# A change to a kernel

A Trainium2 kernel in raw Bass. Each change is traced through the code before it is run; then its result is given, and at the end why.

## The inputs

From the reference program:

~~~python
D_MODEL = 1024
BATCH = 1
SEQ = 256
DEPTH = 1
HEAD_DIM = 64
N_BRANCH = 4
BRANCH_WIDTH = D_MODEL // 2
SWA_HEADS = BRANCH_WIDTH // HEAD_DIM
SWA_KV_HEADS = SWA_HEADS // 4
SWA_WINDOW = 128
SWA_BLOCK = 128
CONV_CH = BRANCH_WIDTH
CONV_WIDTH = 31
FOX_HEADS = BRANCH_WIDTH // HEAD_DIM
FOX_QBLOCK = 128
FOX_FGATE_BIAS = 3.0
MOBA_HEADS = BRANCH_WIDTH // HEAD_DIM
MOBA_BLOCK = 256
MOBA_TOPK = 3
MOBA_QCHUNK = 128
D_FF = 2816
FFN_CONV_WIDTH = 3
REL_BUCKETS = 32
REL_MAX_DIST = 128
N_BIAS_HEADS = SWA_HEADS + MOBA_HEADS
EPS = 1e-6
NEG = -1e30
IN_SIZES = (
    SWA_HEADS * HEAD_DIM, SWA_KV_HEADS * HEAD_DIM, SWA_KV_HEADS * HEAD_DIM,
    2 * CONV_CH,
    FOX_HEADS * HEAD_DIM, FOX_HEADS * HEAD_DIM, FOX_HEADS * HEAD_DIM, FOX_HEADS,
    MOBA_HEADS * HEAD_DIM, MOBA_HEADS * HEAD_DIM, MOBA_HEADS * HEAD_DIM,
    N_BRANCH * D_MODEL,
)
D_IN = sum(IN_SIZES)
IN_SPLITS = tuple(int(s) for s in np.cumsum(IN_SIZES)[:-1])
CHUNK = 64
Q_BLOCK = 128
X_HEADS = 4
def setup_inputs(seed=0):
    out = dict(first_inputs(seed))
    for name, value in second_inputs(seed + 1).items():
        if name != "x":
            out[name + "_2"] = value
    return out
def setup_inputs(seed=0):
    import zlib
    import numpy as np
    out = dict(_drawn_inputs(seed))
    spreads = {}
    factors = {'sinks': 3.907,
     'lambda_k2_2': 3.256,
     'xattn_norm_g_2': 5.12,
     'mem_norm_g_2': 5.295,
     'b_gu_2': 47.185,
     'b_down_2': 54.216,
     'final_norm_g_2': 7.928,
     'ffn_norm_g_2': 6.332,
     'b_router_2': 8.0}
    for name, (base, spread) in spreads.items():
        noise = np.random.default_rng([zlib.crc32(name.encode()), seed]).standard_normal(out[name].shape)
        drawn = base * np.exp(spread * noise) if base else spread * noise
        out[name] = __import__('jax').numpy.asarray(drawn.astype(out[name].dtype))
    for name, factor in factors.items():
        out[name] = (out[name] * factor).astype(out[name].dtype)
    return out
~~~

## The kernel

This version passes the check below. Parts that the changes do not touch are left out, as marked.

~~~python
import math
from contextlib import ExitStack
import concourse.bass as bass
import numpy as np
from concourse import mybir
F32 = mybir.dt.float32
F32R = mybir.dt.float32r
I32 = mybir.dt.int32
ALU = mybir.AluOpType
ACT = mybir.ActivationFunctionType
AX = mybir.AxisListType
P = 128
S = 256
TT = S // P
D = 1024
KT = D // P
BR = D // 2
BT = BR // P
HD = 64
SWA_H, KV_H = 8, 2
# ... lines 21 to 31 left out
ROT, THETA = 16, 500000.0
LAM_INIT = 0.8 - 0.6 * math.exp(-0.3 * 0)
X_H, X_HD = 4, 256
POOL_W = (2, 4, 8, 16)
# ... lines 36 to 41 stand in the diff
OFF, _at = {}, 0
for _n, _s in SIZES.items():
# ... lines 44 to 47 left out
HIGHS = 2
AREAS = 29480
SMALL = 1848
def shape_constants():
    i = np.arange(P)
    parts = {}
# ... lines 54 to 65 left out
    base = (np.float32(THETA) ** (-np.arange(0, ROT, 2, dtype=np.float32) / np.float32(ROT))).astype(np.float32)
    for p in range(P):
        if p % HD < ROT:
            freq[p, 0] = base[(p % HD) % half]
# ... lines 70 to 75 stand in the diff
    inv = np.zeros((P, 4 * 16))
    for g, w in enumerate(POOL_W):
        inv[:, g * 16:(g + 1) * 16] = 1.0 / np.minimum(np.arange(16) + 1, w)
# ... lines 79 to 91 left out
        parts[name] = e
    where, at = {}, 0
# ... lines 94 to 96 left out
    return np.concatenate([np.asarray(a, np.float32) for a in parts.values()], axis=1), where
# ... lines 98 to 110 left out
        self.handle, self.by, self.count, self.at = handle, by, 0, {}
    def step(self, *name):
        self.count += self.by
        if name:
            self.at[name] = self.count
        return self.handle, self.by
    def mark(self, *name):
        self.at[name] = self.count
    def last(self):
        return self, self.count
# ... lines 121 to 125 left out
    def wait_ge(self, done, value):
        if self.passed.get(done, 0) < value:
            self.passed[done] = value
            self.engine.wait_ge(done.handle, value)
class Banks:
    def __init__(self):
        self.of = {}
        self.fresh()
    def fresh(self):
        self.idle, self.until = list(range(8)), [[] for _ in range(8)]
    def take(self, q, name):
        b = self.idle.pop(0)
        for done, step in self.until[b]:
            q.wait_ge(*done[step])
        self.of[name] = b
    def give(self, name, *until):
        b = self.of[name]
        self.until[b] = until
        self.idle.append(b)
class Split:
    def __init__(self, hi, lo):
        self.hi, self.lo = hi, lo
    def __getitem__(self, where):
        return Split(self.hi[where], self.lo[where])
def tiles(ap, n):
    return ap.rearrange("p (n s) -> p n s", n=n)
def hybrid_moe_program(nc, a, out, const_cols):
    ctx = ExitStack()
    with ctx:
# ... lines 155 to 157 left out
        over_pe, over_act, over_dve = (Done(sem(n)) for n in ("over_pe_done", "over_act_done", "over_dve_done"))
        def load_sem(name):
# ... lines 160 to 167 stand in the diff
        def at(name, col, n, parts=P, dt=F32):
            return nc.alloc_sbuf_tensor_at(name, [parts, n], dt, offset=BASE + 4 * col)[:, :]
        def rounded(name, col, n):
            return at(name + "_r", col, n, dt=F32R)
        n_const = sum(w for _, w in const_cols.values())
        CONST, COLS = 0, -(-n_const // 8) * 8
        X = COLS + 4 * P
        H = X + KT * S
# ... lines 176 to 192 left out
        diag_dram = nc.dram_tensor("diag_dram", (BIAS_H, TOEP), F32).ap()
        banks = Banks()
        def bank(name):
            return bank_t[banks.of.get(name, 0)]
        sm_at = [SML]
        def small(name, n, parts=P, dt=F32):
# ... lines 199 to 202 left out
        def C(name, p0=0, p1=P):
            c, w = const_cols[name]
            return const_sb[p0:p1, c:c + w]
        ident, ones = C("ident"), C("ones")
        rows = [
            [("ln1_g", a["ln1_g"][0], 8), ("b_gate", a["b_gate"][0], 32), ("conv_b", a["conv_b"][0], 4),
             ("conv_ln_g", a["conv_ln_g"][0], 4), ("conv_ln_b", a["conv_ln_b"][0], 4), ("ln2_g", a["ln2_g"][0], 8),
             ("ffn_b", a["ffn_conv_b"][0], 44), ("final_g", a["final_g"], 8)],
            [("tap0", a["ffn_conv_w"][0, 0], 44), ("tap1", a["ffn_conv_w"][0, 1], 44),
             ("attn_g", a["attn_norm_g_2"][0], 8), ("xattn_g", a["xattn_norm_g_2"][0], 8),
# ... lines 213 to 246 left out
        GATE = YT + 16 * S
        gate = tiles(at("gate", GATE, 32 * S), 32)
        QKV = GATE + 32 * S
        free = [QKV]
        def area(name, n, parts=P):
            c = free[0]
            free[0] += n
            assert free[0] <= AR + AREAS, (name, free[0] - AR - AREAS)
            return at(name, c, n, parts)
# ... lines 256 to 279 left out
        free[0] = QKV
# ... lines 281 to 292 left out
        free[0] = QKV
# ... lines 294 to 298 left out
        free[0] = GATE
        up, uq, uk = (tiles(area(n, BT * S), BT) for n in ("up", "uq", "uk"))
# ... lines 301 to 307 left out
        two = [at(f"two{i}", AR + 2 * S + i * (16 + S), 16 + S) for i in range(2)]
        rot_tmp = [at(f"rot_tmp{i}", AR + (5 + i) * S, S) for i in range(4)]
        cq, co = memt, mix
# ... lines 311 to 333 stand in the diff
        iota2 = C("iota2")
        y_sb = at("y_sb", H, TT * D).rearrange("p (t d) -> p t d", t=TT)
        w_in, w_in2, w_ckv, w_up, w_down = a["w_in"][0], a["w_in_2"][0], a["w_ckv_2"][0], a["w_up"][0], a["w_down"][0]
        w_gu, w_dn = a["w_gu_2"][0], a["w_down_2"][0]
# ... lines 338 to 413 left out
        def full_of(name):
            return slot_f[slot_of.get(name, "ring0")]
        def parts_of(name):
            return Split(high_r[split_at[name] % HIGHS], slot_r[slot_of.get(name, "ring0")])
        def landed(name):
            return slot_in[slot_of.get(name, "ring0")][("unit", name)]
# ... lines 420 to 435 left out
        MEM_STEPS = ((0, 1), (2, 3), (4, 5), (6, 7), ())
# ... lines 437 to 442 stand in the diff
            return dscore[head] if m == 0 else dscore[DIFF_H + head % 2]
        def engines_of(n):
            return (pe, act, dve) if n < NE else (over_pe, over_act, over_dve)
        def sq_by(norm, i):
            return act if i % 2 or norm in ("mem_g", "final_g", "attn_g") else dve
        def tensor_program(e):
            q = Waits(e)
            def matmul(o, lhs, rhs, start, stop):
                return e.matmul(o, lhs, rhs, start=start, stop=stop, skip_group_check=True)
# ... lines 452 to 455 left out
            def turn(name, src, ready, by):
                for i in range(4):
# ... lines 458 to 460 left out
                    for j in range(2):
                        for t in range(TT):
                            last = e.transpose(b[:, j * S + t * P:j * S + (t + 1) * P],
# ... lines 464 to 681 left out
                w = Split(*(tiles(t, 2) for t in (parts_of(("down", i)).hi, parts_of(("down", i)).lo)))
# ... lines 683 to 808 left out
            q.wait_ge(*wrt_in["wrt"])
            for t in range(TT):
                for k in range(KT):
                    q.wait_ge(*dve["h", "ffn_g", k])
# ... lines 813 to 828 stand in the diff
            matmul(b[:, 0:NE], C("tri"), mask[:, 0, :], True, True)
            matmul(b[:, NE:2 * NE], C("tri"), mask[:, 1, :], True, False)
            matmul(b[:, NE:2 * NE], ones, mask[:, 0, :], False, True)
# ... lines 832 to 920 stand in the diff
                o = Waits(e, q.passed)
                o.wait_ge(*over_dve["table"])
                e.transpose(b_pick[0:NE, 0:P], tbl[:, 0:NE], ident)
                e.transpose(b_pick[0:NE, P:2 * P], tbl[:, NE:2 * NE], ident)
                e.transpose(b_pick[0:NE, 2 * P:3 * P], T_START, ident)
                e.transpose(b_pick[0:NE, 3 * P:4 * P], T_END, ident).then_inc(*over_pe.step("table"))
                o.wait_ge(*over_dve["owner"])
                for t in range(TT):
# ... lines 929 to 941 stand in the diff
            e.dma_start(const_sb[:, 0:4 * P], a["consts"][:, 0:4 * P]).then_inc(*first_in.step("first"))
# ... lines 943 to 952 left out
            def load(q, name, transfers, used_by):
                slot, until = idle.pop(0)
                if until == "block2" or until == "moe":
                    after_all(q, until)
                elif until:
                    q.wait_ge(*until[0][until[1]])
                slot_of[name] = slot
                for view, src in transfers:
                    e.dma_start(view(slot_f[slot]), src).then_inc(*slot_in[slot].step("unit", name))
                idle.append((slot, (used_by, name if isinstance(name, tuple) else (name,))))
            for name, transfers in units.items():
# ... lines 964 to 969 left out
                load(q, name, transfers, pe)
            for slot in ("high0", "high1"):
# ... lines 972 to 994 stand in the diff
                e.dma_start(outv[:, t, :], y_sb[:, t, :]).then_inc(*out_stored.step("out", t))
            q.wait_ge(*out_stored["out", 1])
        def gpsimd_program(e):
# ... lines 998 to 1067 left out
            for g, win in enumerate(POOL_W):
# ... lines 1069 to 1083 left out
                q.wait_ge(*pool.last())
                e.tensor_tensor(o, o, u, ALU.subtract).then_inc(*pool.step("pooled", g))
            pool.mark("xattn start")
            pool.mark("cross start")
# ... lines 1088 to 1096 stand in the diff
            def af(o, i, f, **k):
                return e.activation(o, i, f, **k)
# ... lines 1099 to 1110 left out
            def evac(name, dst, src, step, scale=None):
                q.wait_ge(*pe[step])
                if scale is None:
                    af(dst, src, ACT.Copy).then_inc(*act.step(*name))
                else:
                    af(dst, src, ACT.Copy, scale=scale).then_inc(*act.step(*name))
# ... lines 1117 to 1357 left out
            for two_heads in ((0, 1), (2, 3)):
# ... lines 1359 to 1372 left out
                for head in two_heads:
                    q.wait_ge(*dve["cheads", head])
                    af(mix_s.hi[:, 2 * head:2 * head + 2, :], co[:, 2 * head:2 * head + 2, :], ACT.Copy).then_inc(
                        *act.step("co hi", head))
            act.mark("ffn start")
            add_residual("co", "ffn_g")
# ... lines 1379 to 1423 stand in the diff
                    *act.step("out squares", t))
            for t in range(TT):
                q.wait_ge(*act["out squares", t])
                af(scal[:, 8 + t:9 + t], scal[:, 8 + t:9 + t], ACT.Sqrt, bias=eps_col[EPS2]).then_inc(*act.step("out root", t))
        def vector_program(e):
            q = Waits(e)
            split_done = [0]
            def tt(o, i, j, op):
                return e.tensor_tensor(o, i, j, op)
            def ts(o, i, s1, op1, s2=None, op2=None):
                if op2 is None:
                    return e.tensor_scalar(o, i, s1, None, op1)
                return e.tensor_scalar(o, i, s1, s2, op1, op2)
            def stt(o, i, s, j, op1, op2):
                return e.scalar_tensor_tensor(out=o, in0=i, scalar=s, in1=j, op0=op1, op1=op2)
            def own():
                q.wait_ge(*dve.last())
            def ahead(name, more=1):
                for u in split_order[split_done[0]:split_at[name] + more + 1]:
                    split_done[0] += 1
                    hi, full, lo = high_r[split_at[u] % HIGHS], full_of(u), parts_of(u).lo
# ... lines 1445 to 1450 left out
            def evac(name, dst, src, step):
                q.wait_ge(*pe[step])
                e.tensor_copy(dst, src).then_inc(*dve.step(*name))
# ... lines 1454 to 1489 left out
                e.tensor_copy(diag_sb[i], bank(f"diag{i}")[0:(SWA_H, MOBA_H)[i], 0:TOEP]).then_inc(*dve.step("diag", i))
# ... lines 1491 to 1815 left out
            def spread(c):
                return c.broadcast_to([P, TT, NE])
            per_token = scal[:, 0:3 * TT].rearrange("p (n t o) -> p n t o", n=3, o=1)
            left, total = per_token[:, 0, :, :], per_token[:, 2, :, :]
# ... lines 1820 to 1835 left out
            for t in range(TT):
                e.tensor_tensor_scan(tmp2[:, t, :], ones[:, 0:NE], tmp[:, t, :], 0.0, ALU.mult, ALU.add).then_inc(*dve.step())
            own()
            tt(tmp2, tmp2, spread(left), ALU.is_le).then_inc(*dve.step())
            own()
# ... lines 1841 to 1874 stand in the diff
                if n:
                    q.wait_ge(*engines_of(n - 1)[1]["tanh", n - 1])
                    q.wait_ge(*engines_of(n - 1)[0]["hT", n - 1])
                ts(ga, b_gate[:, :], LIMIT, ALU.min).then_inc(*mine.step("gate in", n))
                ts(upv, b_up[:, :], LIMIT, ALU.min, -LIMIT, ALU.max).then_inc(*mine.step("up in", n))
                q.wait_ge(*mine.last())
                stt(upv, upv, 1.0, ga, ALU.add, ALU.mult).then_inc(*mine.step())
# ... lines 1882 to 1895 stand in the diff
                def mine():
                    o.wait_ge(*over_dve.last())
# ... lines 1898 to 1918 left out
                e.tensor_copy(T_TURNED, b[0:NE, :]).then_inc(*over_dve.step())
                mine()
                ts(T_OWNER, iota2[0:NE, 0:OVER], T_TURNED[:, 384:385], ALU.is_lt).then_inc(*over_dve.step())
# ... lines 1922 to 1940 stand in the diff
                for c in range(2):
                    cs = slice(c * 512, (c + 1) * 512)
                    q.wait_ge(*act["x_tok", t, c])
                    tt(x_tok[:, t, cs], bank(("y", 2 * t + c))[:, :], x_tok[:, t, cs], ALU.add).then_inc(*dve.step("sum", t))
            q.wait_ge(*fg_in["fg"])
            for t in range(TT):
# ... lines 1947 to 1950 left out
                stt(y_sb[:, t, :], x_tok[:, t, :], r, fg_row, ALU.mult, ALU.mult).then_inc(*dve.step("out", t))
        for p, blank in ((tensor_program, pe), (sync_program, None), (gpsimd_program, pool), (scalar_program, act),
# ... lines 1953 to 1959 stand in the diff
        block = ctx.enter_context(nc.Block())
        @block.sync
        def _(e):
            sync_program(e)
        @block.gpsimd
        def _(e):
            gpsimd_program(e)
        @block.scalar
        def _(e):
            scalar_program(e)
        @block.tensor
        def _(e):
            tensor_program(e)
        @block.vector
        def _(e):
# ... lines 1975 to 1995 left out
~~~

## The check

Each version is built for the chip and then run in the instruction-level simulator with its race detector on. The run must end, and the outputs must be finite and agree with the reference within bounds. A version can fail by a data race, a semaphore race, a deadlock, NaN or inf, wrong values, a read of memory that it has not written, or a refusal by the build. The simulator fills memory that was never written with NaN and refuses most reads of bytes that still belong to an earlier tile.

## Change 1, to the kernel above

~~~diff
--- before.py
+++ after.py
@@ -36,6 +36,7 @@
 NE, TOPK = 32, 4
 ALPHA, LIMIT = 1.702, 7.0
 CAP = 64
+BATCH = 4
 OVER = S * TOPK // (CAP + 1)
 TOEP = 384
 SIZES = dict(qa=512, ka=128, va=128, ub=1024, qc=512, kc=512, vc=512, fc=8, qd=512, kd=512, vd=512, gz=4 * D)
@@ -70,6 +71,8 @@
     parts["freq"] = freq
     parts["iota2"] = np.tile(np.arange(CAP), (P, 2))
     parts["part"] = i[:, None]
+    parts["slot"] = i[:, None] % CAP
+    parts["owners"] = np.concatenate([(i[:, None] // 64 == c) & (i[:, None] % NE == np.arange(NE)) for c in range(2)], axis=1)
     q, k = P + i[:, None], np.arange(S)[None, :]
     parts["causal"] = np.where(k <= q, 0.0, NEG)
     parts["chunk1"] = np.where(k // CHUNK <= q // CHUNK, 0.0, NEG)
@@ -160,8 +163,8 @@
             return Done(sem(name + "_landed"), 16)
         first_in, x_in, rest_in, rows_in, relb_in, bfg_in, sinks_in, wfc_in, lams_in, wrt_in, brt_in, pos_in = (
             load_sem(n) for n in ("first", "x", "rest", "rows", "relb", "bfg", "sinks", "wfc", "lams", "wrt", "brt", "pos"))
-        diag_out, fox_in, mem_in, bgu_in, bdn_in, fg_in, out_stored = (
-            load_sem(n) for n in ("diag", "fox", "mem", "bgu", "bdn", "fg", "out"))
+        diag_out, fox_in, mem_in, bias_landed, bdn_in, fg_in, out_stored = (
+            load_sem(n) for n in ("diag", "fox", "mem", "bias", "bdn", "fg", "out"))
         rows_ins = [rows_in] + [load_sem(f"rows{i}") for i in (1, 2, 3)]
         toep_in = [load_sem(f"toep{i}") for i in range(8)]
         BASE = -(-nc.sbuf_base // 64) * 64
@@ -311,23 +314,39 @@
         es = [at(f"es{i}", GATE + i * 512, 512) for i in range(2)]
         ps = [at(f"ps{i}", GATE + (2 + i) * 512, 512) for i in range(2)]
         free[0] = AR
-        h_tok, x_tok = (area(n, TT * D).rearrange("p (t d) -> p t d", t=TT) for n in ("h_tok", "x_tok"))
+        x_tok = area("x_tok", TT * D).rearrange("p (t d) -> p t d", t=TT)
+        HTOK = free[0]
+        ht_hi, ht_lo = (tiles(rounded(n, HTOK + i * TT * D, TT * D), TT) for i, n in enumerate(("h_tok_hi", "h_tok_lo")))
+        free[0] += 2 * TT * D
         def expert_table(name, n=NE):
             return area(name, TT * n).rearrange("p (t n) -> p t n", t=TT)
-        logit, mask, tmp, tmp2, gates_x, pos_x, shift_x = (
-            expert_table(n) for n in ("logit", "mask", "tie", "tie2", "gates_x", "pos_x", "shift_x"))
+        logit, mask, tmp, tmp2, gates_x, shift_x = (
+            expert_table(n) for n in ("logit", "mask", "tie", "tie2", "gates_x", "shift_x"))
         top8 = expert_table("top8", 8)
+        pos_rows, gate_rows = expert_table("pos_rows", 2 * NE), expert_table("gate_rows", 2 * NE)
+        pos_x = pos_rows[:, :, 0:NE]
         cnt, scal = area("cnt", NE), area("scal", 16)
         gates_e = area("gates_e", S)[0:NE, :]
-        bgu, bdn = area("bgu", 2 * D)[0:NE, :], area("bdn", D)[0:NE, :]
+        bdn = area("bdn", D)[0:NE, :]
         fg_row = area("fg_row", D)
-        xg = [area(f"xg{i}", 512) for i in range(2)]
-        sel = [area(f"sel{i}", 256).rearrange("p (t n) -> p t n", t=TT) for i in range(2)]
-        selg = [area(f"selg{i}", 256).rearrange("p (t n) -> p t n", t=TT) for i in range(2)]
-        seT = [area(f"seT{i}", 256) for i in range(2)]
+        def rounded_area(name, n):
+            free[0] += n
+            return rounded(name, free[0] - n, n)
+        rows_e = rounded_area("rows_e", 2 * S)[0:2 * NE, :]
+        owners = rounded_area("owners", 2 * NE).rearrange("p (c n) -> p c n", c=2)
+        bias_r = rounded_area("bias", D)
+        bias_of = [rounded_area(f"bias_of{i}", 2 * CAP) for i in range(2)]
+        sel = rounded_area("sel", TT * BATCH * CAP).rearrange("p (t n) -> p t n", t=TT)
+        gate_hi = rounded_area("gate_hi", TT * NE).rearrange("p (t n) -> p t n", t=TT)
+        seT = [rounded_area(f"seT{i}", S) for i in range(2)]
+        xg = [tiles(at(f"xg{i}", c, KT * BATCH * CAP), KT) for i, c in enumerate((H, X))]
+        GA = free[0]
         ga, upv, th_e = (area(n, 512) for n in ("ga", "upv", "th_e"))
+        bias_in = at("bias_in", GA, D)
         hbT = area("hbT", 512)
-        yb = [area(f"yb{i}", 512) for i in range(2)]
+        y_hi, y_lo = rounded_area("y_hi", 512), rounded_area("y_lo", 512)
+        gate_s, gate_junk = area("gate_s", 8), area("gate_junk", S)
+        places_over = gate_junk.rearrange("p (t n) -> p t n", t=TT)
         tbl = area("tbl", 880)
         LAST_SLOT = AR + AREAS - 6 * SLOT
         assert free[0] <= LAST_SLOT
@@ -437,6 +456,8 @@
         NORM_START = {"ln2_g": "ln2 start", "xattn_g": "xattn start", "ffn_g": "ffn start"}
         T_START, T_END = tbl[:, 192:224], tbl[:, 160:192]
         T_TURNED, T_OWNER = tbl[0:NE, 256:768], tbl[0:NE, 768:768 + OVER]
+        T_PLACES = tbl[:, 800:800 + 4 * OVER].rearrange("p (t n) -> p t n", n=OVER)
+        T_OWNERS = tbl[:, 864:864 + OVER]
         def stat_of(kind, n):
             return stats[2 * KINDS.index(kind) + n % 2]
         def dmap(head, m):
@@ -813,16 +834,16 @@
                     m = matmul(bank("router")[:, t * NE:(t + 1) * NE], h[:, k, t * P:(t + 1) * P], wrt[:, k, :], k == 0, k == KT - 1)
             m.then_inc(*pe.step("router"))
             banks.give("router", (dve, "logits"))
-            def turn_back(name, src):
+            def turn_back(name, src, until):
                 for t in range(TT):
                     for c in range(2):
                         banks.take(q, (name, t, c))
                         for j in range(4):
                             m = e.transpose(bank((name, t, c))[:, j * P:(j + 1) * P], src[:, 4 * c + j, t * P:(t + 1) * P], ident)
                         m.then_inc(*pe.step(name, t, c))
-                        banks.give((name, t, c), (act, (name, t, c)))
-            turn_back("h_tok", h)
-            turn_back("x_tok", x)
+                        banks.give((name, t, c), *until(t, c))
+            turn_back("h_tok", h, lambda t, c: ((act, ("h_tok hi", t, c)), (dve, ("h_tok lo", t, c))))
+            turn_back("x_tok", x, lambda t, c: ((act, ("x_tok", t, c)),))
             banks.take(q, "counts")
             b = bank("counts")
             q.wait_ge(*dve["mask"])
@@ -832,89 +853,114 @@
             matmul(b[:, 2 * NE:3 * NE], ones, mask[:, 0, :], True, False)
             matmul(b[:, 2 * NE:3 * NE], ones, mask[:, 1, :], False, True).then_inc(*pe.step("counts"))
             banks.give("counts", (dve, "counts"))
-            banks.take(q, "gates")
-            q.wait_ge(*dve["gates"])
-            for t in range(TT):
-                m = e.transpose(bank("gates")[0:NE, t * P:(t + 1) * P], gates_x[:, t, :], ident)
-            m.then_inc(*pe.step("gates"))
-            banks.give("gates", (dve, "gates_e"))
             for name in (*(("y", i) for i in range(4)), "b gate", "b up", "b down", "b pick"):
                 banks.take(q, name)
             y_acc = [bank(("y", i)) for i in range(4)]
             b_gate, b_up, b_down, b_pick = (bank("b " + n) for n in ("gate", "up", "down", "pick"))
             sides = [(slice(0, CAP), 0), (slice(CAP, 2 * CAP), 512)]
-            def pick(q, n):
-                mine, acts, dves = engines_of(n)
-                q.wait_ge(*dves["sel", n])
-                q.wait_ge(*act["h_tok", 1, 1])
+            def pick(batch, r, into):
+                q.wait_ge(*dve["sel", batch])
+                for j in range(2):
+                    k = 2 * r + j
+                    for i, part in enumerate((ht_hi, ht_lo)):
+                        for t in range(TT):
+                            q.wait_ge(*((act, dve)[i][("h_tok hi", "h_tok lo")[i], t, k // 4]))
+                            m = matmul(into[:, j * S:(j + 1) * S], part[:, t, k * P:(k + 1) * P], sel[:, t, :],
+                                       i == 0 and t == 0, i == 1 and t == TT - 1)
+                m.then_inc(*pe.step("pick", batch, r))
+            def rows_of(n):
+                q.wait_ge(*act["expert rows"])
+                q.wait_ge(*act["owners"])
+                if 1 <= n <= NE - BATCH:
+                    q.wait_ge(*act["xg", (n - 1) // BATCH + 1, (n - 1) % BATCH])
                 if n:
-                    q.wait_ge(*engines_of(n - 1)[1]["seT", n - 1])
-                for k in range(KT):
-                    for t in range(TT):
-                        m = matmul(b_pick[:, k * CAP:(k + 1) * CAP], h_tok[:, t, k * P:(k + 1) * P], sel[n % 2][:, t, 0:CAP],
-                                   t == 0, t == TT - 1)
-                m.then_inc(*mine.step("pick", n))
-                q.wait_ge(*acts["xg", n])
-                for t in range(TT):
-                    m = e.transpose(b_pick[:, t * P:(t + 1) * P], selg[n % 2][:, t, :], ident)
-                m.then_inc(*mine.step("selT", n))
-            def gate_up(q, n, onehot):
-                mine, acts, dves = engines_of(n)
+                    q.wait_ge(*dve["slot gate", n - 1])
+                matmul(b_pick[:, :], owners[0:2 * NE, 0, n:n + 1].broadcast_to([2 * NE, P]), rows_e, True, True).then_inc(
+                    *pe.step("rows", n))
+            def bias(n):
                 if n:
-                    q.wait_ge(*engines_of(n - 1)[2]["up in", n - 1])
-                q.wait_ge(*bgu_in["bgu"])
+                    q.wait_ge(*dve["up in", n - 1])
+                q.wait_ge(*pool["bias of", n])
+                for i, bk in enumerate((b_gate, b_up)):
+                    matmul(bk[:, :], bias_of[n % 2], bias_r[:, i * 512:(i + 1) * 512], True, False)
+            def gate_up(q, n, k, lhs):
+                g = full_of(("gu", n, k))
+                q.wait_ge(*landed(("gu", n, k)))
                 for bk, base in ((b_gate, 0), (b_up, D)):
                     for rows_, c in sides:
-                        matmul(bk[rows_, :], onehot.broadcast_to([NE, CAP]), bgu[:, c + base:c + base + 512], True, False)
-                q.wait_ge(*acts["xg", n])
-                for k in range(KT):
-                    g = full_of(("gu", n, k))
-                    q.wait_ge(*landed(("gu", n, k)))
-                    for bk, base in ((b_gate, 0), (b_up, D)):
-                        for rows_, c in sides:
-                            m = matmul(bk[rows_, :], xg[n % 2][:, k * CAP:(k + 1) * CAP], g[:, c + base:c + base + 512], False,
-                                       k == KT - 1)
-                    m.then_inc(*mine.step("gu", n, k))
-            def down(q, n):
+                        m = matmul(bk[rows_, :], lhs, g[:, c + base:c + base + 512], False, k == KT - 1)
+                m.then_inc(*engines_of(n)[0].step("gu", n, k))
+            def turn_hidden(q, n):
                 mine, acts, dves = engines_of(n)
                 q.wait_ge(*dves["expert glu", n])
                 if n:
-                    q.wait_ge(*engines_of(n - 1)[1]["y", n - 1])
+                    before = engines_of(n - 1)
+                    q.wait_ge(*before[1]["y hi", n - 1])
+                    q.wait_ge(*before[2]["y lo", n - 1])
                 for j in range(4):
                     m = e.transpose(b_down[:, j * P:(j + 1) * P], upv[:, j * P:(j + 1) * P], ident)
                 m.then_inc(*mine.step("hT", n))
+            def down(q, n, u):
+                mine, acts, dves = engines_of(n)
                 q.wait_ge(*acts["hbT", n])
-                for u in range(KT // 2):
-                    wv = tiles(full_of(("dn", n, u)), 2)
-                    q.wait_ge(*landed(("dn", n, u)))
-                    for kk in range(2):
-                        f = 2 * u + kk
-                        lhs = hbT[:, f % 4 * P + f // 4 * CAP:f % 4 * P + (f // 4 + 1) * CAP]
-                        for rows_, c in sides:
-                            m = matmul(b_down[rows_, :], lhs, wv[:, kk, c:c + 512], f == 0, f == KT - 1)
-                    m.then_inc(*mine.step("dn", n, u))
-            def scatter(q, n, last=False):
+                wv = tiles(full_of(("dn", n, u)), 2)
+                q.wait_ge(*landed(("dn", n, u)))
+                for kk in range(2):
+                    f = 2 * u + kk
+                    lhs = hbT[:, f % 4 * P + f // 4 * CAP:f % 4 * P + (f // 4 + 1) * CAP]
+                    for rows_, c in sides:
+                        m = matmul(b_down[rows_, :], lhs, wv[:, kk, c:c + 512], f == 0, f == KT - 1)
+                m.then_inc(*mine.step("dn", n, u))
+            def scatter(q, n):
                 mine, acts, dves = engines_of(n)
-                q.wait_ge(*acts["y", n])
-                for t in range(TT):
-                    for c in range(2):
-                        m = matmul(y_acc[2 * t + c][:, :], seT[n % 2][c * CAP:(c + 1) * CAP, t * P:(t + 1) * P],
-                                   yb[n % 2][c * CAP:(c + 1) * CAP, :], False, last)
+                q.wait_ge(*dves["seT", n])
+                q.wait_ge(*acts["y hi", n])
+                q.wait_ge(*dves["y lo", n])
+                for part in (y_hi, y_lo):
+                    for t in range(TT):
+                        for c in range(2):
+                            rs = slice(c * CAP, (c + 1) * CAP)
+                            m = matmul(y_acc[2 * t + c][:, :], seT[n % 2][rs, t * P:(t + 1) * P], part[rs, :], False, False)
                 m.then_inc(*mine.step("scatter", n))
-            pick(q, 0)
-            for n in range(NE):
-                gate_up(q, n, ident[0:NE, n:n + 1])
-                if n:
-                    scatter(q, n - 1)
-                else:
+            for r in range(BATCH):
+                pick(0, r, y_acc[r])
+            for n in range(NE + 1):
+                if n < NE:
+                    bias(n)
+                    for k in (0, 1):
+                        q.wait_ge(*act["xg", n // BATCH, k // 2])
+                        gate_up(q, n, k, xg[n // BATCH % 2][:, k, n % BATCH * CAP:(n % BATCH + 1) * CAP])
+                if n == 0:
+                    q.wait_ge(*dve["gate rows"])
+                    for t in range(TT):
+                        m = e.transpose(b_down[0:NE, t * P:(t + 1) * P], gates_x[:, t, :], ident)
+                    m.then_inc(*pe.step("gates"))
+                    for i, src in enumerate((pos_rows, gate_rows)):
+                        for t in range(TT):
+                            m = e.transpose(b_pick[0:2 * NE, i * S + t * P:i * S + (t + 1) * P], src[:, t, :], ident)
+                    m.then_inc(*pe.step("expert rows"))
                     q.wait_ge(*bdn_in["bdn"])
                     q.wait_ge(*dve["gates_e"])
+                    for r in range(BATCH):
+                        q.wait_ge(*act["xg", 0, r])
                     for t in range(TT):
                         for c in range(2):
                             matmul(y_acc[2 * t + c][:, :], gates_e[:, t * P:(t + 1) * P], bdn[:, c * 512:(c + 1) * 512], True, False)
-                if n + 1 < NE:
-                    pick(q, n + 1)
-                down(q, n)
+                if n >= 2:
+                    scatter(q, n - 2)
+                if n < NE:
+                    rows_of(n)
+                if n:
+                    turn_hidden(q, n - 1)
+                for k in range(2, KT):
+                    if n < NE:
+                        q.wait_ge(*act["xg", n // BATCH, k // 2])
+                        gate_up(q, n, k, xg[n // BATCH % 2][:, k, n % BATCH * CAP:(n % BATCH + 1) * CAP])
+                    if n and k >= 4:
+                        down(q, n - 1, k - 4)
+                if n < NE - BATCH:
+                    q.wait_ge(*dve["slot gate", n])
+                    pick(n // BATCH + 1, n % BATCH, b_pick)
             scatter(q, NE - 1)
             q.wait_ge(*dve["flag"])
             with e.If(e.value_load(flag_sb[0:1, 0:1], min_val=0, max_val=S) > 0):
@@ -929,13 +975,34 @@
                     matmul(b_pick[:, t * OVER:(t + 1) * OVER], T_TURNED[:, t * P:(t + 1) * P], T_OWNER, True, True)
                 for t in range(TT):
                     matmul(b_pick[:, (2 + t) * OVER:(3 + t) * OVER], gates_e[:, t * P:(t + 1) * P], T_OWNER, True, True)
+                for j in range(4):
+                    matmul(b_pick[j * NE:(j + 1) * NE, 5 * OVER:6 * OVER], ident[0:NE, 0:NE], T_OWNER, True, True)
                 matmul(b_pick[0:1, 4 * OVER:5 * OVER], C("part", 0, NE), T_OWNER, True, True).then_inc(*over_pe.step("owners"))
+                o.wait_ge(*over_dve["table used"])
                 for i in range(OVER):
                     n = NE + i
-                    o.wait_ge(*over_dve["table used"])
-                    pick(o, n)
-                    gate_up(o, n, T_OWNER[:, i:i + 1])
-                    down(o, n)
+                    o.wait_ge(*over_dve["sel", n])
+                    for k in range(KT):
+                        for p, part in enumerate((ht_hi, ht_lo)):
+                            for t in range(TT):
+                                m = matmul(b_pick[:, k * CAP:(k + 1) * CAP], part[:, t, k * P:(k + 1) * P], sel[:, t, 0:CAP],
+                                           p == 0 and t == 0, p == 1 and t == TT - 1)
+                    m.then_inc(*over_pe.step("pick", n))
+                    o.wait_ge(*over_act["xg", n])
+                    for t in range(TT):
+                        e.transpose(b_pick[:, t * P:(t + 1) * P], places_over[:, t, :], ident)
+                    for t in range(TT):
+                        m = matmul(b_pick[:, S:S + 1], places_over[:, t, :], T_PLACES[:, 2 + t, i:i + 1], t == 0, t == TT - 1)
+                    m.then_inc(*over_pe.step("selT", n))
+                    if i:
+                        o.wait_ge(*over_dve["up in", n - 1])
+                    for j, bk in enumerate((b_gate, b_up)):
+                        matmul(bk[:, :], bias_of[0], bias_r[:, j * 512:(j + 1) * 512], True, False)
+                    for k in range(KT):
+                        gate_up(o, n, k, xg[0][:, k, 0:CAP])
+                    turn_hidden(o, n)
+                    for u in range(KT // 2):
+                        down(o, n, u)
                     scatter(o, n)
         def sync_program(e):
             q = Waits(e)
@@ -972,23 +1039,28 @@
                 idle.append((slot, "moe"))
             for slot in ("h_hi", "memt", "last"):
                 idle.append((slot, "moe"))
-            def expert_weights(q, n, gu, dn):
+            def load_gu(q, n, k, src):
+                load(q, ("gu", n, k), [(lambda s: s, src)], engines_of(n)[0])
+            def load_dn(q, n, u, src):
+                load(q, ("dn", n, u), [(lambda s: tiles(s, 2), src)], engines_of(n)[0])
+            for n in range(NE + 1):
                 for k in range(KT):
-                    load(q, ("gu", n, k), [(lambda s: s, gu(k))], engines_of(n)[0])
-                for u in range(KT // 2):
-                    load(q, ("dn", n, u), [(lambda s: tiles(s, 2), dn(u))], engines_of(n)[0])
-            for n in range(NE):
-                expert_weights(q, n, lambda k: w_gu[n, k * P:(k + 1) * P, :],
-                               lambda u: w_dn[n, u * 256:(u + 1) * 256, :].rearrange("(k p) n -> p k n", p=P))
+                    if n < NE:
+                        load_gu(q, n, k, w_gu[n, k * P:(k + 1) * P, :])
+                    if n and k >= 4:
+                        u = k - 4
+                        load_dn(q, n - 1, u, w_dn[n - 1, u * 256:(u + 1) * 256, :].rearrange("(k p) n -> p k n", p=P))
             q.wait_ge(*dve["flag"])
             with e.If(e.value_load(flag_sb[0:1, 0:1], min_val=0, max_val=S) > 0):
                 o = Waits(e, q.passed)
                 o.wait_ge(*over_dve["owners"])
                 for i in range(OVER):
                     own = e.value_load(flag_sb[0:1, 1 + i:2 + i], min_val=0, max_val=NE - 1)
-                    expert_weights(o, NE + i, lambda k: w_gu[bass.ds(own, 1), k * P:(k + 1) * P, :].rearrange("o p n -> (o p) n"),
-                                   lambda u: w_dn[bass.ds(own, 1), u * 256:(u + 1) * 256, :]
-                                   .rearrange("o (k p) n -> p (o k) n", p=P))
+                    for k in range(KT):
+                        load_gu(o, NE + i, k, w_gu[bass.ds(own, 1), k * P:(k + 1) * P, :].rearrange("o p n -> (o p) n"))
+                    for u in range(KT // 2):
+                        load_dn(o, NE + i, u, w_dn[bass.ds(own, 1), u * 256:(u + 1) * 256, :]
+                                .rearrange("o (k p) n -> p (o k) n", p=P))
             outv = out[0].rearrange("(t p) d -> p t d", p=P)
             for t in range(TT):
                 q.wait_ge(*dve["out", t])
@@ -1088,9 +1160,27 @@
             pool.mark("ffn start")
             pool.mark("moe")
             after_all(q, "moe")
-            e.dma_start(bgu, a["b_gu_2"][0]).then_inc(*bgu_in.step("bgu"))
+            for c in range(2):
+                for part in range(2):
+                    r0 = (2 * c + part) * NE
+                    e.dma_start(bias_in[r0:r0 + NE, :].rearrange("e (g x) -> e g x", g=2),
+                                a["b_gu_2"][0].rearrange("e (g x) -> e g x", g=2)[:, :, c * 512:(c + 1) * 512]).then_inc(
+                                    *bias_landed.step("bias"))
             e.dma_start(bdn, a["b_down_2"][0]).then_inc(*bdn_in.step("bdn"))
             e.dma_start(fg_row, a["final_norm_g_2"].rearrange("(o n) -> o n", o=1).broadcast_to([P, D])).then_inc(*fg_in.step("fg"))
+            q.wait_ge(*act["bias hi"])
+            for c in range(2):
+                rs = slice((2 * c + 1) * NE, (2 * c + 2) * NE)
+                if c:
+                    q.wait_ge(*pool.last())
+                e.tensor_tensor(bias_r[rs, :], bias_in[rs, :], bias_r[rs, :], ALU.subtract).then_inc(*pool.step("bias lo"))
+            q.wait_ge(*act["owners"])
+            q.wait_ge(*pool["bias lo"])
+            for n in range(NE):
+                if n >= 2:
+                    q.wait_ge(*pe["gu", n - 2, 0])
+                e.tensor_copy(bias_of[n % 2].rearrange("p (c s) -> p c s", c=2),
+                              owners[:, :, n:n + 1].broadcast_to([P, 2, CAP])).then_inc(*pool.step("bias of", n))
         def scalar_program(e):
             q = Waits(e)
             split_done = [0]
@@ -1379,45 +1469,57 @@
             root("ffn_g", EPS2, "xattn_g")
             act.mark("moe")
             after_all(q, "moe")
-            for name, dst in (("h_tok", h_tok), ("x_tok", x_tok)):
-                for t in range(TT):
-                    for c in range(2):
-                        evac((name, t, c), dst[:, t, c * 512:(c + 1) * 512], bank((name, t, c))[:, :], (name, t, c))
+            for t in range(TT):
+                for c in range(2):
+                    evac(("h_tok hi", t, c), ht_hi[:, t, c * 512:(c + 1) * 512], bank(("h_tok", t, c))[:, :], ("h_tok", t, c))
+            for t in range(TT):
+                for c in range(2):
+                    evac(("x_tok", t, c), x_tok[:, t, c * 512:(c + 1) * 512], bank(("x_tok", t, c))[:, :], ("x_tok", t, c))
             q.wait_ge(*dve["shifted"])
             af(gates_x, shift_x, ACT.Exp).then_inc(*act.step("gates exp"))
+            af(owners, C("owners").rearrange("p (c n) -> p c n", c=2), ACT.Copy).then_inc(*act.step("owners"))
+            q.wait_ge(*bias_landed["bias"])
+            af(bias_r, bias_in, ACT.Copy).then_inc(*act.step("bias hi"))
             b_gate, b_up, b_down, b_pick = (bank("b " + n) for n in ("gate", "up", "down", "pick"))
-            def pick(q, n):
-                pes, mine, dves = engines_of(n)
-                q.wait_ge(*pes["pick", n])
-                if n >= 2:
-                    q.wait_ge(*engines_of(n - 2)[0]["gu", n - 2, 7])
-                    q.wait_ge(*engines_of(n - 2)[0]["scatter", n - 2])
-                af(xg[n % 2], b_pick[:, :], ACT.Copy).then_inc(*mine.step("xg", n))
-                q.wait_ge(*pes["selT", n])
-                af(seT[n % 2], b_pick[:, 0:S], ACT.Copy, scale=0.5).then_inc(*mine.step("seT", n))
+            def chosen(batch, r, src):
+                q.wait_ge(*pe["pick", batch, r])
+                af(xg[batch % 2][:, 2 * r:2 * r + 2, :], tiles(src[:, :], 2), ACT.Copy).then_inc(*act.step("xg", batch, r))
             def tanh(q, n):
                 pes, mine, dves = engines_of(n)
                 q.wait_ge(*dves["gate in", n])
                 af(th_e, ga, ACT.Tanh, scale=ALPHA / 2).then_inc(*mine.step("tanh", n))
-            def down(q, n):
+            def hidden(q, n):
                 pes, mine, dves = engines_of(n)
                 q.wait_ge(*pes["hT", n])
                 af(hbT, b_down[:, :], ACT.Copy).then_inc(*mine.step("hbT", n))
+            def weighted(q, n):
+                pes, mine, dves = engines_of(n)
                 q.wait_ge(*pes["dn", n, 3])
-                af(yb[n % 2], b_down[:, :], ACT.Copy).then_inc(*mine.step("y", n))
-            pick(q, 0)
-            for n in range(NE):
-                tanh(q, n)
-                if n + 1 < NE:
-                    pick(q, n + 1)
-                down(q, n)
+                q.wait_ge(*dves["slot gate", n])
+                af(y_hi, b_down[:, :], ACT.Copy, scale=gate_s[:, n % 4:n % 4 + 1]).then_inc(*mine.step("y hi", n))
+            for r in range(BATCH):
+                chosen(0, r, bank(("y", r)))
+            evac(("expert rows",), rows_e, b_pick[0:2 * NE, :], ("expert rows",))
+            for n in range(NE + 1):
+                if n:
+                    hidden(q, n - 1)
+                if n < NE:
+                    tanh(q, n)
+                if n:
+                    weighted(q, n - 1)
+                if n < NE - BATCH:
+                    chosen(n // BATCH + 1, n % BATCH, b_pick)
             q.wait_ge(*dve["flag"])
             with e.If(e.value_load(flag_sb[0:1, 0:1], min_val=0, max_val=S) > 0):
                 o = Waits(e, q.passed)
                 for n in range(NE, NE + OVER):
-                    pick(o, n)
+                    o.wait_ge(*over_pe["pick", n])
+                    af(xg[0][:, :, 0:CAP], tiles(b_pick[:, :], KT), ACT.Copy).then_inc(*over_act.step("xg", n))
+                    o.wait_ge(*over_pe["selT", n])
+                    af(seT[n % 2], b_pick[:, 0:S], ACT.Copy).then_inc(*over_act.step("seT", n))
                     tanh(o, n)
-                    down(o, n)
+                    hidden(o, n)
+                    weighted(o, n)
             for t in range(TT):
                 q.wait_ge(*dve["sum", t])
                 af(y_sb[:, t, :], x_tok[:, t, :], ACT.Square, accum_out=scal[:, 8 + t:9 + t], scale=D ** -0.5).then_inc(
@@ -1841,34 +1943,58 @@
             tt(tmp, tmp2, tmp, ALU.mult).then_inc(*dve.step())
             own()
             tt(mask, mask, tmp, ALU.add).then_inc(*dve.step("mask"))
-            own()
-            q.wait_ge(*act["gates exp"])
-            tt(gates_x, gates_x, mask, ALU.mult).then_inc(*dve.step())
-            own()
-            e.tensor_reduce(total, gates_x, AX.X, ALU.add).then_inc(*dve.step())
-            own()
-            e.reciprocal(total, total).then_inc(*dve.step())
-            own()
-            tt(gates_x, gates_x, spread(total), ALU.mult).then_inc(*dve.step("gates"))
+            def low_h(c):
+                for t in range(TT):
+                    part = slice(c * 512, (c + 1) * 512)
+                    q.wait_ge(*act["h_tok hi", t, c])
+                    tt(ht_lo[:, t, part], bank(("h_tok", t, c))[:, :], ht_hi[:, t, part], ALU.subtract).then_inc(
+                        *dve.step("h_tok lo", t, c))
+            def select(batch):
+                es = slice(batch * BATCH, (batch + 1) * BATCH)
+                for t in range(TT):
+                    tt(sel[:, t, :].rearrange("p (e s) -> p e s", e=BATCH),
+                       iota2[:, 0:CAP].rearrange("p (e s) -> p e s", e=1).broadcast_to([P, BATCH, CAP]),
+                       pos_x[:, t, es].rearrange("p (e s) -> p e s", s=1).broadcast_to([P, BATCH, CAP]), ALU.is_equal).then_inc(
+                           *dve.step("sel", batch))
+            low_h(0)
+            e.memset(pos_rows[:, :, NE:2 * NE], 0.0).then_inc(*dve.step())
             q.wait_ge(*pe["counts"])
             b = bank("counts")
             stt(pos_x, b[:, 0:TT * NE].rearrange("p (t n) -> p t n", t=TT), 1.0, mask, ALU.add, ALU.mult).then_inc(*dve.step())
             own()
             ts(pos_x, pos_x, -1.0, ALU.add).then_inc(*dve.step("positions"))
+            own()
+            select(0)
+            low_h(1)
             e.tensor_copy(cnt, b[:, 2 * NE:3 * NE]).then_inc(*dve.step("counts"))
             own()
             e.tensor_reduce(scal[:, 6:7], cnt, AX.X, ALU.max).then_inc(*dve.step())
             own()
             ts(flag_sb[:, 0:1], scal[:, 6:7], -float(CAP), ALU.add, 0.0, ALU.max).then_inc(*dve.step("flag"))
-            evac(("gates_e",), gates_e, bank("gates")[0:NE, 0:S], ("gates",))
-            b_gate, b_up = bank("b gate"), bank("b up")
-            def pick(q, n, pos, gate_of):
-                mine = engines_of(n)[2]
+            q.wait_ge(*act["gates exp"])
+            tt(gates_x, gates_x, mask, ALU.mult).then_inc(*dve.step())
+            own()
+            e.tensor_reduce(total, gates_x, AX.X, ALU.add).then_inc(*dve.step())
+            own()
+            e.reciprocal(total, total).then_inc(*dve.step())
+            own()
+            tt(gates_x, gates_x, spread(total), ALU.mult).then_inc(*dve.step("gates"))
+            own()
+            ts(gate_hi, gates_x, 0.5, ALU.mult).then_inc(*dve.step())
+            own()
+            e.tensor_copy(gate_rows[:, :, 0:NE], gate_hi).then_inc(*dve.step())
+            stt(gate_rows[:, :, NE:2 * NE], gates_x, 0.5, gate_hi, ALU.mult, ALU.subtract).then_inc(*dve.step("gate rows"))
+            b_gate, b_up, b_down, b_pick = (bank("b " + n) for n in ("gate", "up", "down", "pick"))
+            evac(("gates_e",), gates_e, b_down[0:NE, 0:S], ("gates",))
+            def places(n):
+                q.wait_ge(*pe["rows", n])
                 if n >= 2:
-                    q.wait_ge(*engines_of(n - 2)[0]["selT", n - 2])
-                for t in range(TT):
-                    ts(sel[n % 2][:, t, :], iota2, pos(t), ALU.is_equal).then_inc(*mine.step("sel", n))
-                    ts(selg[n % 2][:, t, :], iota2, pos(t), ALU.is_equal, gate_of(t), ALU.mult).then_inc(*mine.step("sel", n))
+                    q.wait_ge(*pe["scatter", n - 2])
+                ts(seT[n % 2], b_pick[:, 0:S], C("slot"), ALU.is_equal).then_inc(*dve.step("seT", n))
+                own()
+                tt(gate_junk, b_pick[:, S:2 * S], seT[n % 2], ALU.mult).then_inc(*dve.step())
+                own()
+                e.tensor_reduce(gate_s[:, n % 4:n % 4 + 1], gate_junk, AX.X, ALU.add).then_inc(*dve.step("slot gate", n))
             def glu_of(q, n):
                 pes, acts, mine = engines_of(n)
                 q.wait_ge(*pes["gu", n, 7])
@@ -1882,14 +2008,19 @@
                 q.wait_ge(*mine.last())
                 q.wait_ge(*acts["tanh", n])
                 stt(upv, th_e, 1.0, upv, ALU.add, ALU.mult).then_inc(*mine.step("expert glu", n))
-            def pick_expert(n):
-                pick(q, n, lambda t: pos_x[:, t, n:n + 1], lambda t: gates_x[:, t, n:n + 1])
-            q.wait_ge(*dve["positions"])
-            pick_expert(0)
-            for n in range(NE):
-                glu_of(q, n)
-                if n + 1 < NE:
-                    pick_expert(n + 1)
+            def low_y(q, n):
+                pes, acts, mine = engines_of(n)
+                q.wait_ge(*acts["y hi", n])
+                stt(y_lo, b_down[:, :], gate_s[:, n % 4:n % 4 + 1], y_hi, ALU.mult, ALU.subtract).then_inc(*mine.step("y lo", n))
+            for n in range(NE + 1):
+                if n < NE:
+                    if n % BATCH == 0 and n + BATCH < NE:
+                        q.wait_ge(*pe["pick", n // BATCH, BATCH - 1])
+                        select(n // BATCH + 1)
+                    places(n)
+                    glu_of(q, n)
+                if n:
+                    low_y(q, n - 1)
             q.wait_ge(*dve["flag"])
             with e.If(e.value_load(flag_sb[0:1, 0:1], min_val=0, max_val=S) > 0):
                 o = Waits(e, q.passed)
@@ -1922,19 +2053,35 @@
                 mine()
                 stt(T_OWNER, iota2[0:NE, 0:OVER], T_TURNED[:, 256:257], T_OWNER, ALU.is_ge, ALU.mult).then_inc(*over_dve.step("owner"))
                 o.wait_ge(*over_pe["owners"])
-                bpos = tbl[:, 800:800 + 4 * OVER].rearrange("p (t n) -> p t n", n=OVER)
+                bpos = T_PLACES
                 e.tensor_copy(bpos, b[:, 0:4 * OVER].rearrange("p (t n) -> p t n", n=OVER)).then_inc(*over_dve.step())
                 for t in range(TT):
                     mine()
                     stt(bpos[:, t, :], iota2[:, 0:OVER], -float(CAP), bpos[:, t, :], ALU.mult, ALU.add).then_inc(*over_dve.step())
                     mine()
                     ts(bpos[:, t, :], bpos[:, t, :], -1.0, ALU.add).then_inc(*over_dve.step())
+                e.tensor_copy(T_OWNERS, b[:, 5 * OVER:6 * OVER]).then_inc(*over_dve.step())
                 e.tensor_copy(flag_sb[0:1, 1:1 + OVER], b[0:1, 4 * OVER:5 * OVER]).then_inc(*over_dve.step("owners"))
                 over_dve.mark("table used")
                 mine()
                 for i in range(OVER):
-                    pick(o, NE + i, lambda t: bpos[:, t, i:i + 1], lambda t: bpos[:, 2 + t, i:i + 1])
-                    glu_of(o, NE + i)
+                    n = NE + i
+                    if i:
+                        o.wait_ge(*over_pe["selT", n - 1])
+                    for t in range(TT):
+                        ts(sel[:, t, 0:CAP], iota2[:, 0:CAP], bpos[:, t, i:i + 1], ALU.is_equal).then_inc(*over_dve.step())
+                        ts(places_over[:, t, :], iota2, bpos[:, t, i:i + 1], ALU.is_equal).then_inc(*over_dve.step())
+                    if i:
+                        o.wait_ge(*over_pe["gu", n - 1, 0])
+                    for c in range(2):
+                        rs = slice(c * CAP, (c + 1) * CAP)
+                        e.tensor_copy(bias_of[0][rs, rs], T_OWNERS[rs, i:i + 1].broadcast_to([CAP, CAP])).then_inc(
+                            *over_dve.step("sel", n))
+                    o.wait_ge(*over_act["seT", n])
+                    ts(gate_s[:, n % 4:n % 4 + 1], b[:, S:S + 1], 0.5, ALU.mult).then_inc(*over_dve.step("slot gate", n))
+                    over_dve.mark("seT", n)
+                    glu_of(o, n)
+                    low_y(o, n)
                 o.wait_ge(*over_pe["scatter", NE + OVER - 1])
             q.wait_ge(*pe["scatter", NE - 1])
             for t in range(TT):
@@ -1953,7 +2100,7 @@
                          (vector_program, dve)):
             p(Blank())
         for d in (pe, act, dve, pool, over_pe, over_act, over_dve, first_in, x_in, rest_in, relb_in, bfg_in, sinks_in, wfc_in,
-                  lams_in, wrt_in, brt_in, pos_in, diag_out, fox_in, mem_in, bgu_in, bdn_in, fg_in, out_stored, *rows_ins,
+                  lams_in, wrt_in, brt_in, pos_in, diag_out, fox_in, mem_in, bias_landed, bdn_in, fg_in, out_stored, *rows_ins,
                   *toep_in, *slot_in.values()):
             d.count = 0
         banks.fresh()
~~~

### Trace

1. Hunks in order.
- `BATCH = 4`.
- Constants `slot` (1 column) and `owners` (64 columns).
- `bgu_in` becomes `bias_landed`.
- Layout: float32r `ht_hi/lo`, `rows_e`, `owners`, `bias_r`, `bias_of`, `sel`, `gate_hi`, `seT`, `y_hi/lo`; `xg` over H and X; `bias_in` over `ga`+`upv`; `places_over` is `gate_junk`.
- `T_PLACES`, `T_OWNERS` in `tbl`.
- `turn_back` releases `h_tok` banks on two engines.
- PE: batched `pick`, `rows_of`, `bias`, skewed expert loop.
- PE overflow: four new matmuls, inline pick.
- Sync: load order.
- Pool: four bias DMAs, `bias lo`, `bias of`.
- ACT: `chosen`, `hidden`, `weighted`.
- DVE: `low_h`, `select`, `places`; `low_y`; overflow loop.
- Reset list.

2. Space, in words: 6144+384+16+256+48+256+2048+512+64+1024+256+512+64+512+1536+512+1024+264+880 = 16312, against 15472 before. `SLOT` is left out; `g[:, c + base:c + base + 512]` reaches column 2048, so `LAST_SLOT` stands 6·2048 = 12288 words below `AR + AREAS`; the words above are 65248 bytes. OVER = 1024//65 = 15: `T_PLACES` 800:860, `T_OWNERS` 864:879, inside 880. The constants grow by 65 words; the full total cannot be formed.

3. Does the first bank rotation deadlock? With eight banks in FIFO order, `counts` gets the bank of `h_tok` (0,0) and needs `"h_tok lo",0,0`. DVE runs `low_h(0)` before `q.wait_ge(*pe["counts"])`. The `y` takes need `low_h(1)`, `b pick` needs `dve["counts"]`; both come before DVE next waits on PE. `low_h` waits `act["h_tok hi", t, c]`, so ACT and DVE never read one bank together.

4. Removed `own()` after `mask`. Its next DVE reader, the `pos_x` stt, follows `pe["counts"]`, and PE waited `dve["mask"]`. The memset of `pos_rows[:, :, NE:2 * NE]` is covered by the next `own()`; PE transposes only after `gate rows`. The copy and stt into `gate_rows` write disjoint halves.

5. Bias. Four DMAs step one semaphore; `at["bias"]` ends at 64 and is the only value waited. Row block (2c+part)·32 holds side c, columns g·512 hold gate or up. ACT writes all of `bias_r`; Pool waits `bias hi` and turns rows 32:64 and 96:128 into the remainder. `bias_of[p, c, s]` is 1 for p//64 = c and p%32 = n, so output partition 64c+s sums hi and lo of side c. Can DVE overwrite `bias_in` early through `ga`? `glu_of(0)` waits `gu,0,7`, behind `bias(0)`, `bias of 0` and `bias lo`: no. Pool's rewrite at n = 2 waits `pe["gu", 0, 0]`; the Trainium skill's "PSUM — Partial Sum Buffer" states that matmuls start and complete in program order, so `bias(0)` has finished.

6. `xg` aliases. Each is 8·4·64 = 2048 words = `KT * S`. `chosen` waits `pe["pick", ...]`, later than the router and `turn_back` reads of `h` and `x`. Batch 2 overwrites `xg[0]` from n = 4 on, after the matmuls of n = 3. At n = 4, k = 6 waits `xg,1,3`, picked at the end of n = 3. `y_sb` over H is written after `dve["sum"]`, behind the last scatter.

7. `b_pick` chain. n = 0: transposes, ACT `expert rows`, `rows_of(0)` waits it, `places(0)` waits `rows`, `pick(1,0)` waits `slot gate 0`, `chosen(1,0)` reads. n = 1: `rows_of` waits `xg,1,0`. n = 28: waits `xg,7,3`, the last pick. n = 29 to 31: `slot gate n−1` orders it. In `pick` the j = 1 start comes after the j = 0 group is complete, and a start clears bits, not data.

8. `b_down`, `y_hi`, `sel`, `seT`. PE waits `gates_e` at n = 0, before `turn_hidden(0)`. `turn_hidden(n)` waits `y hi` and `y lo` of n−1. `low_y` waits `y hi`. `weighted(n−1)` waits `dn,n−1,3`, which is later on PE than `scatter(n−2)`, the last reader of `y_hi`. `select(b+1)` waits `pick,b,3`. `places(n)` waits `scatter n−2`. `y_acc` restarts only after the four `xg,0,r` waits.

9. Cycle in a middle trip, n = 5? PE: `up in 4`, `y lo 3`, `xg,2,0`, `expert glu 4`, `hbT 4`, `slot gate 5`. DVE trip 4 needs `rows 4`, `gu,4,7`, `tanh 4`, `y hi 3`; ACT trip 4 needs `hT 3`, `gate in 4`, `dn,3,3`, `pick,2,0`. These trace back to PE trip 4; `hbT 4` and `slot gate 5` trace back to `turn_hidden` and `rows_of` earlier in PE trip 5. Sync loads gu 0–4, dn 0, gu 5, dn 1 and so on, which is PE's order of use. At n = 32: scatter 30, down 31, scatter 31.

10. Values. `owners[0:64, 0, n]` sums rows n and n+32: position plus 0, gate hi plus lo. Positions are integers from −1 to 255. The Trainium skill does not say how float32r rounds; these values need eight bits. `seT` matches p%64, so positions of 64 and above select nothing. `gate_s` carries 0.5·gate, replacing the old `scale=0.5`. Empty slots give 0 times a finite value.

11. Overflow branch. `T_OWNERS[p, i]` is the owner row p%32. DVE writes only the diagonal blocks of `bias_of[0]`; the other blocks hold the zeros of Pool's n = 30 copy under the same name. At i = 0 DVE has passed `gu,31,7`, after the last read of `sel` and `bias_of[0]`; for i > 0 it waits `selT` and `gu,n−1,0`. On `b_pick`: pick, ACT `xg`, `selT`, ACT `seT`, then DVE reads column 256 after `over_act["seT", n]`; the line binding `b` is left out. `mark("seT", n)` sits at the `slot gate` count, so scatter inherits ACT's write. The next pick follows `scatter(o, n)`, which waited `y lo`. The bias restart at i = 0 follows PE's wait on `expert glu 31`.

12. Operand legality. Each DVE op has at most one PSUM input; Pool touches only SBUF. float32r operands are written by ACT, DVE or Pool, never by DMA. The j = 3 overflow matmul writes from partition 96; the Trainium skill's "TensorE: Matmul & The Clock Gate" lists 0/32/64/96 as tile positions, while also noting a quadrant-3 bug for one weight bus. The two row tiles of `scatter` go to different banks, 2t and 2t+1. On the step-0 float32r stationary operand in `rows_of` the Trainium skill does not say; it remains a build risk, as does partition 96.

13. No fault follows from the printed lines. The riskiest new access is the three-engine reuse of `b_pick`, closed by `q.wait_ge(*act["xg", (n - 1) // BATCH + 1, (n - 1) % BATCH])` and the two `slot gate` waits. A build refusal over step 12 or over the unseen space total ranks first among what remains, float32r precision second. The version is expected to pass.

Verdict before the run: it passes the check (chance of passing: 64 in 100).

### Result

The version passed the check. It also gave the right result on a Trainium2 chip.

## Why change 1 passed

A near version read memory that it had not written, or went out of bounds:

~~~text
RuntimeError: Attempt to read data for sbuf tensor y_hi_f_212 (id: 169) accessed memory that's potentially conflicting with
  - y_hi_r_210 (line 172, 
~~~

From that version to this one:

~~~diff
--- before.py
+++ after.py
@@ -324,7 +324,5 @@
             expert_table(n) for n in ("logit", "mask", "tie", "tie2", "gates_x", "shift_x"))
         top8 = expert_table("top8", 8)
-        POS_ROWS = free[0]
         pos_rows, gate_rows = expert_table("pos_rows", 2 * NE), expert_table("gate_rows", 2 * NE)
-        gate_rows_r = rounded("gate_rows", POS_ROWS + TT * 2 * NE, TT * 2 * NE).rearrange("p (t n) -> p t n", t=TT)
         pos_x = pos_rows[:, :, 0:NE]
         cnt, scal = area("cnt", NE), area("scal", 16)
@@ -337,11 +335,8 @@
         rows_e = rounded_area("rows_e", 2 * S)[0:2 * NE, :]
         owners = rounded_area("owners", 2 * NE).rearrange("p (c n) -> p c n", c=2)
-        BIAS = free[0]
         bias_r = rounded_area("bias", D)
-        bias_f = at("bias_sums", BIAS, D)
         bias_of = [rounded_area(f"bias_of{i}", 2 * CAP) for i in range(2)]
-        SEL = free[0]
         sel = rounded_area("sel", TT * BATCH * CAP).rearrange("p (t n) -> p t n", t=TT)
-        sel_f = at("sel_f", SEL, TT * P).rearrange("p (t n) -> p t n", t=TT)
+        gate_hi = rounded_area("gate_hi", TT * NE).rearrange("p (t n) -> p t n", t=TT)
         seT = [rounded_area(f"seT{i}", S) for i in range(2)]
         xg = [tiles(at(f"xg{i}", c, KT * BATCH * CAP), KT) for i, c in enumerate((H, X))]
@@ -350,8 +345,7 @@
         bias_in = at("bias_in", GA, D)
         hbT = area("hbT", 512)
-        YB = free[0]
         y_hi, y_lo = rounded_area("y_hi", 512), rounded_area("y_lo", 512)
-        y_hi_f = at("y_hi_f", YB, 512)
         gate_s, gate_junk = area("gate_s", 8), area("gate_junk", S)
+        places_over = gate_junk.rearrange("p (t n) -> p t n", t=TT)
         tbl = area("tbl", 880)
         LAST_SLOT = AR + AREAS - 6 * SLOT
@@ -997,14 +991,12 @@
                     o.wait_ge(*over_act["xg", n])
                     for t in range(TT):
-                        e.transpose(b_pick[:, t * P:(t + 1) * P], sel_f[:, t, :], ident)
+                        e.transpose(b_pick[:, t * P:(t + 1) * P], places_over[:, t, :], ident)
                     for t in range(TT):
-                        m = matmul(b_pick[:, S:S + 1], sel_f[:, t, :], T_PLACES[:, 2 + t, i:i + 1], t == 0, t == TT - 1)
+                        m = matmul(b_pick[:, S:S + 1], places_over[:, t, :], T_PLACES[:, 2 + t, i:i + 1], t == 0, t == TT - 1)
                     m.then_inc(*over_pe.step("selT", n))
                     if i:
                         o.wait_ge(*over_dve["up in", n - 1])
                     for j, bk in enumerate((b_gate, b_up)):
-                        for c, (rows_, _) in enumerate(sides):
-                            matmul(bk[rows_, :], T_OWNERS[rows_, i:i + 1].broadcast_to([CAP, CAP]), bias_f[rows_, j * 512:(j + 1) * 512],
-                                   True, False)
+                        matmul(bk[:, :], bias_of[0], bias_r[:, j * 512:(j + 1) * 512], True, False)
                     for k in range(KT):
                         gate_up(o, n, k, xg[0][:, k, 0:CAP])
@@ -1989,8 +1981,8 @@
             tt(gates_x, gates_x, spread(total), ALU.mult).then_inc(*dve.step("gates"))
             own()
-            ts(gate_rows_r[:, :, 0:NE], gates_x, 0.5, ALU.mult).then_inc(*dve.step())
-            own()
-            stt(gate_rows[:, :, NE:2 * NE], gates_x, 0.5, gate_rows_r[:, :, 0:NE], ALU.mult, ALU.subtract).then_inc(
-                *dve.step("gate rows"))
+            ts(gate_hi, gates_x, 0.5, ALU.mult).then_inc(*dve.step())
+            own()
+            e.tensor_copy(gate_rows[:, :, 0:NE], gate_hi).then_inc(*dve.step())
+            stt(gate_rows[:, :, NE:2 * NE], gates_x, 0.5, gate_hi, ALU.mult, ALU.subtract).then_inc(*dve.step("gate rows"))
             b_gate, b_up, b_down, b_pick = (bank("b " + n) for n in ("gate", "up", "down", "pick"))
             evac(("gates_e",), gates_e, b_down[0:NE, 0:S], ("gates",))
@@ -2020,5 +2012,5 @@
                 pes, acts, mine = engines_of(n)
                 q.wait_ge(*acts["y hi", n])
-                stt(y_lo, b_down[:, :], gate_s[:, n % 4:n % 4 + 1], y_hi_f, ALU.mult, ALU.subtract).then_inc(*mine.step("y lo", n))
+                stt(y_lo, b_down[:, :], gate_s[:, n % 4:n % 4 + 1], y_hi, ALU.mult, ALU.subtract).then_inc(*mine.step("y lo", n))
             for n in range(NE + 1):
                 if n < NE:
@@ -2078,5 +2070,12 @@
                         o.wait_ge(*over_pe["selT", n - 1])
                     for t in range(TT):
-                        ts(sel[:, t, 0:P], iota2, bpos[:, t, i:i + 1], ALU.is_equal).then_inc(*over_dve.step("sel", n))
+                        ts(sel[:, t, 0:CAP], iota2[:, 0:CAP], bpos[:, t, i:i + 1], ALU.is_equal).then_inc(*over_dve.step())
+                        ts(places_over[:, t, :], iota2, bpos[:, t, i:i + 1], ALU.is_equal).then_inc(*over_dve.step())
+                    if i:
+                        o.wait_ge(*over_pe["gu", n - 1, 0])
+                    for c in range(2):
+                        rs = slice(c * CAP, (c + 1) * CAP)
+                        e.tensor_copy(bias_of[0][rs, rs], T_OWNERS[rs, i:i + 1].broadcast_to([CAP, CAP])).then_inc(
+                            *over_dve.step("sel", n))
                     o.wait_ge(*over_act["seT", n])
                     ts(gate_s[:, n % 4:n % 4 + 1], b[:, S:S + 1], 0.5, ALU.mult).then_inc(*over_dve.step("slot gate", n))
~~~

The weakest place is the float32r hi/lo split, where one engine writes the rounded part and another reads it back. In `weighted`, ACT writes `y_hi`, allocated as `y_hi_r`. In `low_y`, DVE waits `acts["y hi", n]` and runs `stt(y_lo, b_down[:, :], gate_s[...], y_hi, ALU.mult, ALU.subtract)`, reading the same tensor that ACT wrote.

The near version laid a second tensor over those 512 words, `y_hi_f = at("y_hi_f", YB, 512)`, and passed `y_hi_f` to that `stt`. The wait was the same, so the order was not the fault. Neither diff prints a write under the name `y_hi_f`, and the message names the pair: a read of `y_hi_f_212` conflicting with `y_hi_r_210`. The message shows this much: the simulator refused a read through a tensor with no printed write of its own, over bytes written under another tensor. It does not give a wider rule. In that version PE transposed `gate_rows`, half of it written as `gate_rows_r`, before the first `low_y`, and the run did not stop there. On a chip the alias would likely have read the same bytes (not run).

The passing version also drops the other aliases. `gate_rows_r` gives way to a separate `gate_hi` copied into `gate_rows`. In the overflow branch `sel_f` gives way to `places_over`, a view of `gate_junk` that DVE writes, and `bias_f` to `bias_r`. The message does not name these; `sel_f` and `bias_f` would likely be refused the same way (not run). The new aliases that remain, `bias_in` and `xg`, are written under their own names first.

The trace in hindsight. The orderings in steps 7, 8 and 11 hold, but none decided the point that the near version failed on: step 8 says only "`low_y` waits `y hi`" and never checks the name read. Steps 5, 6 and 11 did check aliases.

Step 2 inferred `SLOT` = 2048 from a slice, and step 11 rested on the left-out binding of `b`. The result settles the build doubts of step 12 (partition 96, the step-0 float32r operand), the space total and float32r precision for these inputs. It does not show that the overflow branch ran.

To carry over. When a change splits a value into a float32r high part and a remainder, check that each read-back names the tensor that was written, not a second `at(...)` allocation over the same offset.
